# A change to a kernel

A Trainium2 kernel in raw Bass. Each change is traced through the code before it is run; then its result is given, and at the end why.

## The inputs

From the reference program:

~~~python
D_MODEL = 1024
BATCH = 1
SEQ = 512
DEPTH = 2
DEC_BATCH = 1
DEC_SEQ = 64
PAST_LEN = 256
CHUNK = 64
QBLK = 128
HEAD_DIM = 64
N_HEADS = D_MODEL // 128
BRANCH_W = N_HEADS * HEAD_DIM
N_BRANCH = 3
N_IDX = 4
IDX_DIM = 64
TOPK_MAX = 256
ROT_DIM = HEAD_DIM // 4
ROPE_THETA = 500000.0
D_FF = ((8 * D_MODEL // 3 + 255) // 256) * 256
CONV_W = 3
FORGET_BIAS = 2.0
EPS = 1e-6
NEG = -1e30
IN_SIZES = (BRANCH_W, HEAD_DIM, HEAD_DIM, N_IDX * IDX_DIM, IDX_DIM, N_IDX,
            BRANCH_W, BRANCH_W, BRANCH_W,
            BRANCH_W, BRANCH_W, BRANCH_W, N_HEADS)
IN_W = sum(IN_SIZES)
kernel_name = 'hybrid_stream_encoder_dsa_stickbreak_fox_step'
_drawn_inputs = setup_inputs
def setup_inputs(seed: int = 0) -> dict:
    key = jax.random.key(seed)
    ks = jax.random.split(key, 24)
    f32 = jnp.float32
    nrm = lambda k, shape, scale=1.0: scale * jax.random.normal(k, shape, f32)
    F2 = 2 * D_FF
    return {
        'x_prompt': nrm(ks[0], (BATCH, SEQ, D_MODEL)),
        'x_sample': nrm(ks[1], (DEC_BATCH, DEC_SEQ, D_MODEL)),
        'cache_a_k': nrm(ks[2], (DEPTH, DEC_BATCH, PAST_LEN, HEAD_DIM)),
        'cache_a_v': nrm(ks[3], (DEPTH, DEC_BATCH, PAST_LEN, HEAD_DIM)),
        'cache_a_idx_k': nrm(ks[4], (DEPTH, DEC_BATCH, PAST_LEN, IDX_DIM)),
        'cache_b_k': nrm(ks[5], (DEPTH, DEC_BATCH, PAST_LEN, N_HEADS, HEAD_DIM)),
        'cache_b_v': nrm(ks[6], (DEPTH, DEC_BATCH, PAST_LEN, N_HEADS, HEAD_DIM)),
        'cache_c_k': nrm(ks[7], (DEPTH, DEC_BATCH, PAST_LEN, N_HEADS, HEAD_DIM)),
        'cache_c_v': nrm(ks[8], (DEPTH, DEC_BATCH, PAST_LEN, N_HEADS, HEAD_DIM)),
        'cache_c_logf': jax.nn.log_sigmoid(FORGET_BIAS + nrm(ks[9], (DEPTH, DEC_BATCH, PAST_LEN, N_HEADS))),
        'state_ffn_conv': nrm(ks[10], (DEPTH, DEC_BATCH, CONV_W - 1, F2)),
        'norm_mix': 1.0 + nrm(ks[11], (DEPTH, D_MODEL), 0.02),
        'w_in': nrm(ks[12], (DEPTH, D_MODEL, IN_W), D_MODEL ** -0.5),
        'b_f': FORGET_BIAS + nrm(ks[13], (DEPTH, N_HEADS), 0.5),
        'w_branch': nrm(ks[14], (DEPTH, N_BRANCH, BRANCH_W, D_MODEL), BRANCH_W ** -0.5),
        'w_gate': nrm(ks[15], (DEPTH, D_MODEL, N_BRANCH * D_MODEL), D_MODEL ** -0.5),
        'w_out': nrm(ks[16], (DEPTH, D_MODEL, D_MODEL), D_MODEL ** -0.5),
        'norm_ffn': 1.0 + nrm(ks[17], (DEPTH, D_MODEL), 0.02),
        'w_up': nrm(ks[18], (DEPTH, D_MODEL, F2), D_MODEL ** -0.5),
        'conv_w': nrm(ks[19], (DEPTH, CONV_W, F2), CONV_W ** -0.5),
        'conv_b': nrm(ks[20], (DEPTH, F2), 0.02),
        'w_down': nrm(ks[21], (DEPTH, D_FF, D_MODEL), D_FF ** -0.5),
        'norm_final': 1.0 + nrm(ks[22], (D_MODEL,), 0.02),
    }
def setup_inputs(seed=0):
    import zlib
    import numpy as np
    out = dict(_drawn_inputs(seed))
    spreads = {}
    factors = {}
    for name, (base, spread) in spreads.items():
        noise = np.random.default_rng([zlib.crc32(name.encode()), seed]).standard_normal(out[name].shape)
        drawn = base * np.exp(spread * noise) if base else spread * noise
        out[name] = __import__('jax').numpy.asarray(drawn.astype(out[name].dtype))
    for name, factor in factors.items():
        out[name] = (out[name] * factor).astype(out[name].dtype)
    return out
~~~

## The kernel

This version passes the check below. Parts that the changes do not touch are left out, as marked.

~~~python
from contextlib import ExitStack
import concourse.bass as bass
from concourse import mybir
F32 = mybir.dt.float32
F32R = mybir.dt.float32r
BF16 = mybir.dt.bfloat16
ALU = mybir.AluOpType
ACT = mybir.ActivationFunctionType
AX_X = mybir.AxisListType.X
P = 128
D_MODEL = 1024
KD = D_MODEL // P
# ... lines 13 to 15 left out
T = TP + TS
HALF = T // 2
PAST = 256
KEYS = T + PAST
HD = 64
HEADS = 8
# ... lines 22 to 31 left out
ROT = 16
# ... lines 33 to 35 left out
B, C, A = 0, 1, 2
# ... lines 37 to 48 left out
RAW_SLOTS = 2
# ... lines 50 to 71 left out
PAIRS = HEADS // 2
# ... lines 73 to 75 left out
SP_Z, SP_S, SP_X = 1024, (1280, 1408, 1792), 1920
STAGE = ((0, 1024), (1024, 2048), (2048, 2560), (2560, 2944))
I_SEG = ((0, 512, 640), (1024, 384, 256), (1792, 256, 0))
# ... lines 79 to 84 left out
def encoder(nc, xT, w, const, masks, par, ki_past, v_past, bc_k_past, bc_v_past, lf_past,
            y, o_ki, o_k, o_v, o_av, o_lf, o_conv):
    with ExitStack() as ctx:
        def sb(name, shape, dt=F32):
            return ctx.enter_context(nc.sbuf_tensor(name, shape, dt))
        def shared(*groups):
            made, size = [], 0
            for group in groups:
                with ExitStack() as stage:
                    made += [stage.enter_context(nc.sbuf_tensor(n, s, d)) for n, s, d in group]
                words = 0
                for _, s, d in group:
                    n = 1
                    for m in s[1:]:
                        n *= m
                    words += n // 2 if d == BF16 else n
                size = max(size, words)
            sb(groups[0][0][0] + "_space", [P, size])
            return made
        x = sb("x", [P, KD, T])
        xh = sb("xh", [P, KD, T], F32R)
        xl = sb("xl", [P, KD, T], F32R)
        q, k, v, g, _, oh, _, ol, ah, al = shared(
            [("q", [P, 4, T], F32), ("k", [P, 4, KEYS], F32), ("v", [P, 7, HEADS * HD], F32),
             ("g", [P, KD, T], F32)],
# ... lines 110 to 124 stand in the diff
            [("before_xp", [P, 2944 + 2 * T], F32), ("xp", [P, KD, 2 * TS], F32R)])
        scores = sb("scores", [P, 1152])
        scores_s = sb("scores_s", [P, PAST + TS])
        top8 = sb("top8", [P, 4, 8])
        raw = [sb(f"raw{i}", [P, 1024]) for i in range(RAW_SLOTS)]
# ... lines 130 to 134 left out
        cf, _, tri = shared(
# ... lines 136 to 152 left out
        clf, one8, nf = zf[0:HEADS, 4 * T:4 * T + PAST], zf[0:HEADS, 2600:2600 + TP], zf[0:HEADS, 3136:3136 + KEYS]
        part16 = zf[0:HEADS, 4 * T:4 * T + KEYS // 2].bitcast(BF16)
        dbank = [ctx.enter_context(nc.psum_tensor(f"d{i}", [P, 1024], F32)) for i in range(2)]
        ab = ctx.enter_context(nc.psum_tensor("ab", [P, 4, 512], F32))
        dv = [d[:, 512 - HALF:512 + HALF] for d in dbank]
        dhalf = [[d[:, 512 - HALF:512], d[:, 512:512 + HALF]] for d in dbank]
        norm_out = [ab[:, 0, 512 - HALF:512], ab[:, 1, 0:HALF]]
        norm_both = ab[:].rearrange("p a b -> p (a b)")[:, 512 - HALF:512 + HALF]
        iq1_out = [ab[:, 2, 512 - HALF:512], ab[:, 3, 0:HALF]]
        iq1_both = ab[:].rearrange("p a b -> p (a b)")[:, 1536 - HALF:1536 + HALF]
        turned_small = ab[:, 0, 0:5 * TURNED]
        def sem(name):
            return ctx.enter_context(nc.semaphore(name))
        carrier = sem("carrier")
        s_x = [sem(f"s_x{j}") for j in range(KD)]
        s_par, s_const, s_masks, s_bf = sem("s_par"), sem("s_const"), sem("s_masks"), sem("s_bf")
        s_taps, first_chunk, prescaled = sem("s_taps"), sem("first_chunk"), sem("prescaled")
        s_angles, past_k2 = sem("s_angles"), sem("past_k2")
        landed = [sem(f"landed{i}") for i in range(RAW_SLOTS)]
        high_done, low_done, chunks = sem("high_done"), sem("low_done"), sem("chunks")
        dfree = [sem("dfree0"), sem("dfree1")]
        shifted, norms, acc_ready, lns, rstd_ready, iq1_taken, xh_ready = map(sem, (
            "shifted", "norms", "acc_ready", "lns", "rstd_ready", "iq1_taken", "xh_ready"))
        xl_ready = [sem("xl_even"), sem("xl_odd")]
        first_squares, last_square, last_sum = sem("first_squares"), sem("last_square"), sem("last_sum")
        first_half, last_x, samples_paired = sem("first_half"), sem("last_x"), sem("samples_paired")
        roped = sem("roped")
        past_i, past_b, past_c = sem("past_i"), sem("past_b"), sem("past_c")
        v_taken, v_ready, small_turned, small_taken = sem("v_taken"), sem("v_ready"), sem("small_turned"), sem("small_taken")
        logf_mm, ly_ready, lt_ready, logf_ready, fparts_ready = map(sem, (
            "logf_mm", "ly_ready", "lt_ready", "logf_ready", "fparts_ready"))
# ... lines 184 to 189 stand in the diff
        z_ready, gate_lns, gate_subs = sem("z_ready"), sem("gate_lns"), sem("gate_subs")
        hb_ready, taps, conv_done, silu_done, act_ready, ah_ready, al_ready = map(sem, (
            "hb_ready", "taps", "conv_done", "silu_done", "act_ready", "ah_ready", "al_ready"))
        st_ki, st_k, st_v, st_small, st_lf, st_conv, st_y = map(sem, (
            "st_ki", "st_k", "st_v", "st_small", "st_lf", "st_conv", "st_y"))
        layer_stored = sem("layer_stored")
        conv_rows, y_ready = sem("conv_rows"), sem("y_ready")
        dve_steps, act_steps, pool_steps = sem("dve_steps"), sem("act_steps"), sem("pool_steps")
# ... lines 198 to 217 left out
        ntri, none = tri[:, 0:P], tri[:, P:2 * P]
# ... lines 219 to 230 left out
        block = ctx.enter_context(nc.Block())
        @block.sync
        def _(sp):
# ... lines 234 to 244 stand in the diff
                sp.dma_start(raw[u % 2][:], w[u]).then_inc(landed[u % 2], 16)
                if u == 2:
                    sp.dma_start(w1[:, 0:M_END], masks).then_inc(s_masks, 16)
                if u == 3:
                    for a, rows in in_rows(const[:, C_COS:C_END]):
                        sp.dma_start(cf[a:a + 8, C_COS:C_END], rows).then_inc(s_angles, 16)
                if u == 7:
                    sp.dma_start(pr[:, R_CW:R_END], par[:, R_CW:R_END]).then_inc(s_taps, 16)
                if u % UNITS == 5:
                    l = u // UNITS
                    if l:
                        sp.wait_ge(idx_added, l * 8)
                    for a, rows in in_rows(ki_past[l:l + 1].rearrange("a p t n -> (a p) t n")):
                        sp.dma_start(k2[a:a + 8, :, T:KEYS], rows).then_inc(past_k2, 16)
                if u % UNITS == 9:
                    l = u // UNITS
                    sp.wait_ge(roped, l * 8 + 1)
# ... lines 262 to 272 stand in the diff
            n = [0]
            def square(j):
                if j == 0:
                    pool.tensor_tensor(sumsq[:], x[:, 0, :], x[:, 0, :], ALU.mult).then_inc(pool_steps, 1)
# ... lines 277 to 280 left out
                pool.tensor_tensor(sq[:], x[:, j, :], x[:, j, :], ALU.mult).then_inc(pool_steps, 1)
                n[0] += 1
                pool.wait_ge(pool_steps, n[0])
                pool.tensor_tensor(sumsq[:], sumsq[:], sq[:], ALU.add).then_inc(pool_steps, 1)
                n[0] += 1
            def low_z(l, kk):
                pool.wait_ge(xh_ready, (l * 3 + 1) * KD + kk + 1)
                pool.tensor_tensor(xl[:, kk, :], z[:, kk, :], xh[:, kk, :].bitcast(F32), ALU.subtract).then_inc(xl_ready[1], 1)
            for l in range(LAYERS):
# ... lines 290 to 294 left out
                for m in (B, C):
# ... lines 296 to 301 left out
                    pool.dma_start(ov[:, 0:TP, :].rearrange("a (t p) n -> (a p) t n", p=P), v[:, 0:4, :]).then_inc(st_v, 16)
                    pool.dma_start(ov[:, TP:T, :].rearrange("a p n -> (a p) n"), v[0:TS, 4, :]).then_inc(st_v, 16)
                    if m == B:
                        for p in range(PAIRS):
# ... lines 306 to 311 stand in the diff
                    wait_taken(pool, l, D_OUT + j)
                    square(j)
                pool.wait_ge(pool_steps, n[0])
                pool.sem_inc(acc_ready, 1)
                for f in range(2):
                    with pool.Fori(0, FH) as i:
                        pool.wait_ge(ah_ready, l * FT + f * FH + i + 1)
                        pool.tensor_tensor(al[:, bass.ds(i, 1), :].rearrange("p a n -> p (a n)"), at[:],
                                           ah[:, bass.ds(i, 1), :].rearrange("p a n -> p (a n)").bitcast(F32),
                                           ALU.subtract).then_inc(al_ready, 1)
# ... lines 322 to 337 left out
        def _(act):
            steps = [0]
            split = [0]
            def high_parts(l, upto, at_chunk=None):
                while split[0] <= upto:
                    c = split[0]
                    high_part(l * CHUNKS, l * (UNITS // 2), c)
# ... lines 345 to 353 stand in the diff
                if v_ + in_half in TURNED_UNITS:
                    act.activation(as_turned(wh[:, c % SPLIT_SLOTS, :], 0), as_stored(stored, 0), ACT.Copy)
                    act.activation(as_turned(wh[:, c % SPLIT_SLOTS, :], 1), as_stored(stored, 1), ACT.Copy).then_inc(high_done, 1)
                else:
                    act.activation(wh[:, c % SPLIT_SLOTS, :], stored, ACT.Copy).then_inc(high_done, 1)
            def shift(tile, half):
                for a in range(0, P, 32):
                    b = a + 32 if a % 64 == 0 else a - 32
                    ins = act.activation(half[a:a + 32, :], tile[b:b + 32, :], ACT.Copy)
                ins.then_inc(shifted, 1)
            def rsqrt_of(count, part=slice(0, T)):
                act.wait_ge(norms, count)
                act.activation(rstd[:, part], norm_both[:, part], ACT.Ln, bias=eps[:], scale=1.0 / D_MODEL).then_inc(lns, 1)
                act.wait_ge(lns, count)
                act.activation(rstd[:, part], rstd[:, part], ACT.Exp, scale=-0.5).then_inc(rstd_ready, 1)
            def round_x(kk, gain):
                act.activation(xh[:, kk, :], x[:, kk, :], ACT.Copy, scale=gain).then_inc(xh_ready, 1)
            def round_z(l, kk):
                act.wait_ge(z_ready, l * KD + kk + 1)
                act.activation(xh[:, kk, :], z[:, kk, :], ACT.Copy).then_inc(xh_ready, 1)
            def gate_ln(l, m, h):
                wait_taken(act, l, D_G[m] + 2 * h)
                part = tmp[:]
                act.activation(part, g[:, h, :], ACT.Abs).then_inc(act_steps, 1)
                steps[0] += 1
                act.wait_ge(act_steps, l * ACT_STRIDE + steps[0])
                act.activation(part, part, ACT.Exp, scale=-1.0).then_inc(act_steps, 1)
                steps[0] += 1
                act.wait_ge(act_steps, l * ACT_STRIDE + steps[0])
                act.activation(part, part, ACT.Ln, bias=1.0).then_inc(gate_lns, 1)
            def gate_exp(l, m, h):
                act.wait_ge(gate_subs, l * 24 + 8 * m + h + 1)
                act.activation(g[:, h, :], g[:, h, :], ACT.Exp).then_inc(gates_ready, 1)
            act.preload_act_table_set("natural_log_exp_and_others")
            act.wait_ge(s_par, 16)
# ... lines 389 to 396 stand in the diff
                act.activation(z[:, kk, :] if kk else sumsq[:], x[:, kk, :], ACT.Square).then_inc(first_squares, 1)
                if kk in (4, 5):
                    high_part(0, 0, kk)
            for l in range(LAYERS):
# ... lines 401 to 417 left out
                act.dma_start(k[:, :, T:KEYS], bc_k_past[2 * l:2 * l + 1].rearrange("a p t n -> (a p) t n")).then_inc(past_b, 16)
# ... lines 419 to 428 left out
                for m in (B, C, A):
                    if m == C:
                        act.wait_ge(chunks, chunks_done(l, 2 * U_BR[B] + KD))
                        act.dma_start(k[:, :, T:KEYS], bc_k_past[2 * l + 1:2 * l + 2].rearrange("a p t n -> (a p) t n")).then_inc(past_c, 16)
# ... lines 433 to 435 left out
                    if m == B:
                        for pair in range(2):
                            for s in range(4):
# ... lines 439 to 443 left out
                                if s < 3:
                                    a, n, _ = I_SEG[s]
# ... lines 446 to 448 left out
                                else:
                                    act.activation(w1[:, I_SAMPLES:I_SAMPLES + PAST + TS], ab[:, 2, 0:PAST + TS], ACT.Relu).then_inc(relus, 1)
# ... lines 451 to 462 left out
                    for p in range(PAIRS):
                        cg = 2 * U_G[m] + 4 * p
                        if m == B:
                            t3 = l * 3 * PAIRS + 3 * p
                            at_step = {}
                            def soft_abs(s):
                                act.wait_ge(zs, t3 + s + 1)
                                a, b = YZX[s]
                                act.activation(w1[:, a:b], slot_of(m, s), ACT.Abs).then_inc(act_steps, 1)
                                steps[0] += 1
                                at_step[s] = steps[0]
                            def soft_exp(s):
                                act.wait_ge(act_steps, here + at_step[s])
                                a, b = YZX[s]
                                act.activation(w1[:, a:b], w1[:, a:b], ACT.Exp, scale=-1.0).then_inc(act_steps, 1)
                                steps[0] += 1
                                at_step[s] = steps[0]
                            def soft_ln(s):
                                act.wait_ge(act_steps, here + at_step[s])
                                a, b = YZX[s]
                                act.activation(w1[:, a:b], w1[:, a:b], ACT.Ln, bias=1.0).then_inc(soft, 1)
                            def weigh(s):
                                act.wait_ge(sufs, t3 + s + 1)
                                if p:
                                    act.wait_ge(pvs, l * 3 * PAIRS + p)
                                a, b = YZX[s]
                                act.activation(w2[:, a:b], slot_of(m, s), ACT.Exp).then_inc(atts, 1)
                            if p:
                                high_parts(l, cg + 3)
                            for n_, step_ in enumerate((soft_abs, soft_exp, soft_ln)):
# ... lines 493 to 500 left out
                            soft_abs(2)
                            soft_exp(2)
                            soft_ln(2)
# ... lines 504 to 509 stand in the diff
                            gate_exp(l, m, 2 * p)
                            weigh(2)
                            high_parts(l, cg + 6)
                            continue
                        first_pair = m == C and p == 0
                        t4 = l * 8 * PAIRS + 4 * (PAIRS * (m - C if m == C else 1) + p)
# ... lines 516 to 538 left out
                        def turn_step(s):
                            act.wait_ge(turned, t4 + s + 1)
                            if s == 0:
                                act.wait_ge(pvs, l * 3 * PAIRS + PAIRS * m + p)
                            a, b = STAGE[s]
                            o = 512 if s == 3 else 0
                            act.activation(w2[:, a:b], dbank[1 - gate_bank(m)][:, o:o + b - a], ACT.Copy).then_inc(pts, 1)
# ... lines 546 to 598 left out
                def silu(f, i):
                    act.wait_ge(conv_done, START + 2 * (l * FT + f * FH + i) + 1)
                    act.activation(cv[:, 0, :], cv[:, 0, :], ACT.Silu).then_inc(silu_done, 1)
                def round_a(f, i):
                    act.wait_ge(act_ready, START + l * FT + f * FH + i + 1)
                    act.activation(ah[:, bass.ds(i, 1), :].rearrange("p a n -> p (a n)"), at[:], ACT.Copy).then_inc(ah_ready, 1)
# ... lines 605 to 611 left out
                if l == 0:
                    act.wait_ge(s_taps, 16)
# ... lines 614 to 634 left out
            def prescale(half, j):
                part = slice(HALF * half, HALF * half + HALF)
                act.activation(z[:, j, part], x[:, j, part], ACT.Copy, scale=pr[:, R_GE + j:R_GE + j + 1]).then_inc(prescaled, 1)
# ... lines 638 to 641 left out
            for half in range(2):
# ... lines 643 to 645 left out
                act.wait_ge(last_x, half + 1)
# ... lines 647 to 649 left out
        def _(dve):
# ... lines 651 to 656 left out
            def settle():
                dve.wait_ge(dve_steps, base[0] + steps[0])
            def low_part(before, c, in_half=0):
                dve.wait_ge(high_done, before + c + 1)
                stored = raw[(c // 2) % 2][:, (c % 2) * 512:(c % 2) * 512 + 512]
                highs, lows = wh[:, c % SPLIT_SLOTS, :].bitcast(F32), wl[:, c % SPLIT_SLOTS, :]
                if c // 2 + in_half in TURNED_UNITS:
                    dve.tensor_tensor(as_turned(lows, 0), as_stored(stored, 0), as_turned(highs, 0), ALU.subtract)
                    dve.tensor_tensor(as_turned(lows, 1), as_stored(stored, 1), as_turned(highs, 1), ALU.subtract).then_inc(low_done, 1)
                else:
                    dve.tensor_tensor(lows, stored, highs, ALU.subtract).then_inc(low_done, 1)
# ... lines 668 to 687 left out
            def rope(l, n, tile, half):
                dve.wait_ge(shifted, l * 7 + n + 1)
                step(dve.tensor_tensor(tile, tile, cf[:, C_COS:C_COS + T], ALU.mult))
                step(dve.tensor_tensor(half, half, cf[:, C_SIN:C_SIN + T], ALU.mult))
                settle()
                dve.tensor_tensor(tile, tile, half, ALU.add).then_inc(roped, 1)
            def plus(l, p, s):
                dve.wait_ge(soft, (l * PAIRS + p) * 3 + s + 1)
# ... lines 696 to 698 left out
            def sums_of(l, p):
                plus(l, p, 0)
                dve.tensor_copy(hi[:, 0:1024], w1[:, 0:1024]).then_inc(sp_his, 1)
# ... lines 702 to 704 left out
                dve.tensor_tensor(lo[:, 1024:1920], w1[:, 1024:1920], hi[:, 1024:1920].bitcast(F32), ALU.subtract).then_inc(sp_los, 1)
            def stage_of(l, m, p, s):
                return l * 8 * PAIRS + 4 * (PAIRS * (0 if m == C else 1) + p) + s + 1
            def max_step(l, m, p, s):
                dve.wait_ge(ss, stage_of(l, m, p, s))
                if s == 0:
                    last = dve.reduce_max(nm[:, 0:2], ab[:, 0:2, :], AX_X, negate=True)
                elif s == 1:
                    dve.reduce_max(nm[:, 2:4], ab[:, 2:4, 0:128], AX_X, negate=True)
                    last = dve.reduce_max(nm[:, 4:6], ab[:, 2:4, 128:512], AX_X, negate=True)
                elif s == 2:
                    last = dve.reduce_max(nm[:, 6:8], ab[:, 0:2, 0:256], AX_X, negate=True)
                else:
                    last = dve.reduce_max(nm[:, 8:9], ab[:, 2, 0:384], AX_X, negate=True)
                last.then_inc(maxes, 1)
            def scale_step(l, m, p, s):
                dve.wait_ge(exps, stage_of(l, m, p, s))
                c0, c1 = ((0, 2), (2, 6), (6, 8), (8, 9))[s]
                step(dve.reciprocal(ri[:, c0:c1], rs[:, c0:c1]))
                settle()
                for i in range(2):
                    a = STAGE[s][0]
                    if s == 0:
                        a += 512 * i
                        last = dve.tensor_scalar(w1[:, a:a + 512], w1[:, a:a + 512], ri[:, i:i + 1], None, ALU.mult)
                    elif s == 1:
                        a += 512 * i
                        dve.tensor_scalar(w1[:, a:a + 128], w1[:, a:a + 128], ri[:, 2 + i:3 + i], None, ALU.mult)
                        last = dve.tensor_scalar(w1[:, a + 128:a + 512], w1[:, a + 128:a + 512], ri[:, 4 + i:5 + i], None, ALU.mult)
                    elif s == 2:
                        a += 256 * i
                        last = dve.tensor_scalar(w1[:, a:a + 256], w1[:, a:a + 256], ri[:, 6 + i:7 + i], None, ALU.mult)
                    elif i == 0:
                        last = dve.tensor_scalar(w1[:, a:a + 384], w1[:, a:a + 384], ri[:, 8:9], None, ALU.mult)
                last.then_inc(scaled, 1)
            def split_high(p):
                dve.tensor_copy(oh[:, p, :], q[:, p, :]).then_inc(oh_ready, 1)
            def split_low(l, m, p):
                dve.wait_ge(oh_ready, l * 12 + 4 * m + p + 1)
                dve.tensor_tensor(ol[:, p, :], q[:, p, :], oh[:, p, :].bitcast(F32), ALU.subtract).then_inc(ol_ready, 1)
            def take_output(l, m, p):
                dve.wait_ge(pvs, l * 3 * PAIRS + PAIRS * m + p + 1)
                dve.tensor_copy(q[:, p, :], o_bank(m)).then_inc(o_ready, 1)
                return l * 3 * PAIRS + PAIRS * m + p + 1
# ... lines 749 to 751 left out
            def gate_sub(l, m, h):
                dve.wait_ge(gate_lns, l * 24 + 8 * m + h + 1)
                dve.scalar_tensor_tensor(g[:, h, :], g[:, h, :], 0.0, tmp[:], ALU.min, ALU.subtract).then_inc(gate_subs, 1)
            step(dve.memset(fparts[:], 0.0))
            step(dve.memset(eps[:], EPS))
            step(dve.memset(av[64:P, 4, :], 0.0))
            settle()
# ... lines 759 to 766 stand in the diff
                dve.wait_ge(first_squares, kk + 1)
                settle()
                step(dve.tensor_tensor(sumsq[:], sumsq[:], z[:, kk, :], ALU.add))
                if kk in (4, 5):
                    low_part(0, kk)
            settle()
            dve.sem_inc(acc_ready, 1)
            first = steps[0]
            def pair_samples():
                dve.tensor_copy(xp[:, :, 0:TS], xh[:, :, TP:T].bitcast(F32))
                dve.tensor_copy(xp[:, :, TS:2 * TS], xl[:, :, TP:T].bitcast(F32)).then_inc(samples_paired, 1)
            def constants():
# ... lines 779 to 783 left out
                dve.tensor_copy(cb[:], w1[:, 0:M_END]).then_inc(s_bf, 1)
            for l in range(LAYERS):
# ... lines 786 to 796 left out
                dve.scalar_tensor_tensor(iq[:, 1, :], iq1_both, 0.125, rstd[:], ALU.mult, ALU.mult).then_inc(iq1_taken, 1)
# ... lines 798 to 813 left out
                for r, row in enumerate(ROWS):
# ... lines 815 to 819 left out
                for s in range(2):
                    for r in range(2):
                        ins = dve.tensor_copy(k2[64 * r:64 * r + 64, s, 0:T], z[64 * s:64 * s + 64, 7, :])
                ins.then_inc(roped, 1)
                low_parts(l, 11)
                rope(l, 1, iq[:, 0, :], scores[:, 0:T])
# ... lines 826 to 836 stand in the diff
                step(dve.scalar_tensor_tensor(spf, ly, 0.0, lt, ALU.max, ALU.add))
                settle()
                dve.tensor_scalar(lfo, spf, -1.0, None, ALU.mult).then_inc(logf_ready, 1)
                take_query(l, B, 1)
                low_parts(l, 15)
                def forget_sums():
                    dve.wait_ge(past_i, 32 * (l + 1))
                    step(dve.tensor_tensor_scan(nf[:, 0:TP], one8, spf[:, 0:TP], 0.0, ALU.mult, ALU.add))
                    step(dve.tensor_tensor_scan(nf[:, T:KEYS], one8[:, 0:PAST], clf, 0.0, ALU.mult, ALU.subtract))
                    settle()
                    step(dve.tensor_tensor_scan(nf[:, TP:T], one8[:, 0:TS], spf[:, TP:T], nf[:, KEYS - 1:KEYS], ALU.mult, ALU.add))
                    settle()
# ... lines 849 to 857 left out
                def index_adds(pair, s):
                    dve.wait_ge(relus, l * 8 + 4 * pair + s + 1)
                    for i in range(2 if s < 3 else 1):
# ... lines 861 to 865 left out
                        if pair or i:
                            dve.wait_ge(idx_added, l * 14 + (7 * pair + I_ADDS[s] - 1 if i else I_ADDS[s]))
                            dve.scalar_tensor_tensor(dst, src, wt, dst, ALU.mult, ALU.add).then_inc(idx_added, 1)
                        else:
                            dve.tensor_scalar(dst, src, wt, None, ALU.mult).then_inc(idx_added, 1)
                for m in (B, C, A):
                    for j in range(2 if m == B else 0, 4):
# ... lines 873 to 884 left out
                        if m == C and j == 0:
                            pair_samples()
                        low_parts(l, 2 * U_Q[m] + 2 * j + 5)
                        if m == A and j:
                            rope(l, 2 + j, q[:, j - 1, :], scores[:, T * ((j - 1) % 2):T * ((j - 1) % 2) + T])
                        if m == A and j == 2:
                            max_step(l, m, 0, 0)
                    if m == B:
                        dve.wait_ge(idx_added, l * 14 + 14)
                        step(dve.tensor_copy(w1[0:TS, 0:PAST + TS], scores_s[TS:P, :]))
                        settle()
# ... lines 896 to 901 stand in the diff
                        step(dve.memset(chosen[0:TS, 1344:1408], NEG))
                        settle()
                    if m != A:
                        for n in range(7):
# ... lines 906 to 916 left out
                        dve.scalar_tensor_tensor(v[0:TS, 4, :], values[0:TS, 0:512], rt[0:TS, 5:6], v[0:TS, 4, :], ALU.mult, ALU.add).then_inc(dfree[D_V[m] % 2], 1)
# ... lines 918 to 952 left out
                    for p in range(PAIRS):
                        cg = 2 * U_G[m] + 4 * p
                        if m == B:
# ... lines 956 to 960 left out
                                sums_of(l, p)
                            if p:
                                gate_sub(l, m, 2 * p - 1)
                            gate_take(l, m, 2 * p)
# ... lines 965 to 971 stand in the diff
                            if p == PAIRS - 1:
                                dve.wait_ge(st_k, 16 * (2 * l + m + 1))
                                for o in range(p):
                                    split_high(o)
                            top_round(2 * p)
                            if p < PAIRS - 1:
# ... lines 978 to 980 left out
                        if p:
                            max_step(l, m, p, 0)
# ... lines 983 to 989 left out
                        if p or m == A:
                            scale_step(l, m, p, 1)
# ... lines 992 to 997 left out
                        if m == C:
                            top_round(8 + 2 * p)
                        low_parts(l, cg + 4)
# ... lines 1001 to 1010 stand in the diff
                                top_round(9 + 2 * p)
                            else:
                                dve.wait_ge(st_k, 16 * (2 * l + m + 1))
                                for o in range(p):
# ... lines 1015 to 1018 left out
                    o = take_output(l, m, PAIRS - 1)
                    dve.wait_ge(o_ready, o)
                    split_high(PAIRS - 1)
# ... lines 1022 to 1056 left out
                for j in range(KD):
# ... lines 1058 to 1063 left out
                    dve.tensor_tensor(x[:, j, :], x[:, j, :], dv[d % 2], ALU.add).then_inc(dfree[d % 2], 1)
# ... lines 1065 to 1072 left out
                dve.tensor_tensor(sumsq[:], sumsq[:], tmp[:], ALU.add).then_inc(last_sum, 1)
# ... lines 1074 to 1078 left out
                if l == 0:
                    dve.wait_ge(s_taps, 16)
                def ffn_low(f, i, c):
                    low_part(l * CHUNKS + f * (2 * U_HALF) + 4 * i, 2 * U_UP + 4 + c)
                def take_up(f, i, s):
# ... lines 1084 to 1088 left out
                    dve.tensor_tensor(hb[:, s, 516:580], hv[:, 512:576], rstd[:, 512:576], ALU.mult).then_inc(hb_ready, 1)
# ... lines 1090 to 1092 left out
                def convolve(f, i, s):
# ... lines 1094 to 1096 left out
                    dve.scalar_tensor_tensor(cv[:, s, :], hb[:, s, 1:T + 3], pr[:, bass.ds(R_CW + CONV * row + 1, 1)],
                                             cv[:, s, :], ALU.mult, ALU.add).then_inc(dve_steps, 1)
                    dve.wait_ge(dve_steps, now + 1)
                    dve.scalar_tensor_tensor(cv[:, s, :], hb[:, s, 0:T + 2], pr[:, bass.ds(R_CW + CONV * row, 1)],
                                             cv[:, s, :], ALU.mult, ALU.add).then_inc(conv_done, 1)
                for f in range(2):
                    with dve.Fori(0, FH) as i:
# ... lines 1104 to 1116 left out
                        dve.tensor_tensor(at[:, TP:T], cv[:, 0, TP + 2:T + 2], cv[:, 1, TP + 2:T + 2], ALU.mult).then_inc(act_ready, 1)
                    last = f and l == LAYERS - 1
                    for j in range(KD - last):
# ... lines 1120 to 1128 left out
                        dve.tensor_tensor(x[:, j, :], x[:, j, :], dv[d % 2], ALU.add).then_inc(dfree[d % 2], 1)
# ... lines 1130 to 1136 left out
            def end_half(half):
                part = slice(HALF * half, HALF * half + HALF)
                dve.tensor_tensor(x[:, KD - 1, part], x[:, KD - 1, part], dv[(D_DOWN + KD - 1) % 2][:, part], ALU.add).then_inc(last_x, 1)
                dve.wait_ge(last_x, half + 1)
                dve.tensor_tensor(tmp[:, part], x[:, KD - 1, part], x[:, KD - 1, part], ALU.mult).then_inc(last_sum, 1)
            def final(half, a, b):
                part = slice(HALF * half, HALF * half + HALF)
                dve.wait_ge(prescaled, KD * half + b)
                root = rstd[:, part].unsqueeze(1).broadcast_to((P, b - a, HALF))
                dve.tensor_tensor(z[:, a:b, part], z[:, a:b, part], root, ALU.mult).then_inc(y_ready, 1)
# ... lines 1147 to 1159 left out
        def _(pe):
# ... lines 1161 to 1179 left out
            def norm_sum(count):
# ... lines 1181 to 1185 left out
                sum_half(1, sumsq).then_inc(norms, 1)
# ... lines 1187 to 1197 left out
            def gate_blocks(l, m, h, blocks):
                d = gate_bank(m)
                for kk in blocks:
                    if kk == 0:
                        pe.wait_ge(dfree[d], freed(l, D_G[m] + 2 * h))
                    c, n = 2 * U_G[m] + 2 * h + kk // 4, kk % 4
                    if n == 0:
                        pe.wait_ge(low_done, l * CHUNKS + c + 1)
                    hi_w, lo_w = wh[:, c % SPLIT_SLOTS, n * P:n * P + P], wl[:, c % SPLIT_SLOTS, n * P:n * P + P]
                    for w_, r_, first, last in ((hi_w, xh, True, False), (hi_w, xl, False, False), (lo_w, xh, False, True)):
                        for half in range(2):
                            ins = pe.matmul(dhalf[d][half], w_, r_[:, kk, HALF * half:HALF * half + HALF],
                                            start=first and kk == 0, stop=last and kk == KD - 1)
                    if n == 3:
                        ins.then_inc(chunks, 1)
            def branch_first(l, m):
# ... lines 1214 to 1232 left out
                pe.wait_ge(o_ready, l * 3 * PAIRS + PAIRS * m + PAIRS)
# ... lines 1234 to 1255 left out
            for l in range(LAYERS):
# ... lines 1257 to 1306 left out
                for m in (B, C, A):
                    spare = dbank[1 - gate_bank(m)]
                    def val(h, t):
                        return av[:, t, :] if m == A else v[:, t, h * HD:(h + 1) * HD]
                    if m == B:
# ... lines 1312 to 1322 left out
                        def logits_z(p):
# ... lines 1324 to 1329 left out
                            pe.matmul(sample_at[0], identb, sample_mask2, start=False, stop=False, skip_group_check=True).then_inc(zs, 1)
# ... lines 1331 to 1336 left out
                        def sums_y():
                            for i in range(2):
                                for part, last in ((hi, False), (lo, True)):
# ... lines 1340 to 1342 left out
                                    pe.matmul(ab[:, i, 256:384], none, sp3, start=False, stop=last, skip_group_check=True)
                                    ins = pe.matmul(ab[:, i, 384:512], ntri, sp3, start=False, stop=last, skip_group_check=True)
                            ins.then_inc(sufs, 1)
                        def sums_z():
                            for part, last in ((hi, False), (lo, True)):
                                for i in range(2):
                                    pe.matmul(ab[:, 2 + i, 0:256], ntri, part[:, SP_Z + 512 * i:SP_Z + 512 * i + 256], start=False, stop=False, skip_group_check=True)
                                    pe.matmul(ab[:, 2 + i, P:256], none, part[:, 512 * i + 384:512 * i + 512], start=False, stop=last, skip_group_check=True)
                                for j, after in enumerate(((), (2, 0), (0,))):
                                    ins = pe.matmul(sample_at[j], ntri, part[:, SP_S[j]:SP_S[j] + P], start=False, stop=last and not after, skip_group_check=True)
                                    for u in after:
                                        ins = pe.matmul(sample_at[j], none, part[:, SP_S[u]:SP_S[u] + P], start=False, stop=last and u == 0, skip_group_check=True)
# ... lines 1355 to 1365 stand in the diff
                                for i in range(2):
                                    ins = pe.matmul(spare[:, 512 * i:512 * i + 512], ntri, part[:, 512 * i:512 * i + 512], start=False, stop=last, skip_group_check=True)
                            ins.then_inc(sufs, 1)
                        def values(p):
                            for t in range(4):
                                n = TP - t * P
                                for i, r in enumerate(ROWS):
                                    a = (SP_X + 512 * i, 512 * i, SP_Z + 512 * i, 512 * i + 384)[t]
                                    pe.matmul(spare[r, t * P:TP], val(2 * p + i, t), w2[:, a:a + n], start=t == 0, stop=t == 3, skip_group_check=True)
                            for j in range(3):
                                for i, r in enumerate(ROWS):
# ... lines 1377 to 1404 left out
                        for p in range(PAIRS):
# ... lines 1406 to 1413 left out
                            else:
# ... lines 1415 to 1420 left out
                                gate_blocks(l, m, 2 * p, range(0, 4))
                                pe.wait_ge(o_ready, l * 3 * PAIRS + p)
                                logits_x(p)
                                gate_blocks(l, m, 2 * p, range(4, 8))
                            pe.wait_ge(sp_los_pool, b + 1)
# ... lines 1426 to 1434 stand in the diff
                        pe.wait_ge(atts, l * 3 * PAIRS + 3 * PAIRS)
                        values(PAIRS - 1)
                    else:
                        base4 = l * 8 * PAIRS + 4 * PAIRS * (0 if m == C else 1)
                        def keys(r, p):
                            return k2[r, 0, :] if m == A else k[r, p, :]
                        def bias(out, h, t, n):
                            if m == A:
                                c0 = (0, 128, 384, 768)[t]
                                return pe.matmul(out, identb, chosen[:, c0:c0 + n], start=False, stop=True, skip_group_check=True)
                            pe.matmul(out, cb[:, M_SEL + h * P:M_SEL + (h + 1) * P], fparts[:, 0:n], start=False, stop=False, skip_group_check=True)
                            return pe.matmul(out[:, n - P:n], identb, cb[:, M_CA:M_CA + P], start=False, stop=True, skip_group_check=True)
# ... lines 1447 to 1470 left out
                        def scores_samples(p):
# ... lines 1472 to 1474 left out
                            if m == A:
                                pe.matmul(ab[:, 2, 0:384], ident2, chosen[:, 1280:1664], start=False, stop=True, skip_group_check=True).then_inc(ss, 1)
# ... lines 1477 to 1480 left out
                            pe.matmul(ab[:, 2, 0:P], ident2, cb[:, M_CAN:M_CAN + P], start=False, stop=True, skip_group_check=True).then_inc(ss, 1)
# ... lines 1482 to 1500 left out
                        if m == C:
# ... lines 1502 to 1508 left out
                            for j in (2, 3):
                                wait_taken(pe, l, D_Q[C] + j)
                            wait_taken(pe, l, D_K[C])
# ... lines 1512 to 1525 left out
                        for p in range(PAIRS):
# ... lines 1527 to 1529 left out
                            if p:
                                pe.wait_ge(o_ready, l * 3 * PAIRS + PAIRS * m + p)
# ... lines 1532 to 1608 left out
def _constants(np):
# ... lines 1610 to 1615 left out
    half = ROT // 2
# ... lines 1617 to 1663 left out
        for m, kk, vv in ((B, bk, bv), (C, ck, cvv)):
# ... lines 1665 to 1704 left out
    ins = {
        "xT": xs.T.reshape(KD, P, T).transpose(1, 0, 2),
        "w": _stream(np, *map(f, (w_in, w_branch, w_gate, w_out, w_up, w_down))),
        "const": const,
        "masks": masks,
        "par": par,
# ... lines 1711 to 1729 left out
    yy, ki, kk, vv, avv, lf, cs = (r[f"out_{n}"] for n in outs)
    yy = yy.transpose(2, 1, 0).reshape(T, D_MODEL)
    ki = ki.transpose(0, 2, 1)
    kk = kk.reshape(LAYERS, 2, P, 4, T).transpose(1, 0, 4, 3, 2).reshape(2, LAYERS, T, HEADS, HD)
# ... lines 1734 to 1739 left out
~~~

## The check

Each version is built for the chip and then run in the instruction-level simulator with its race detector on. The run must end, and the outputs must be finite and agree with the reference within bounds. A version can fail by a data race, a semaphore race, a deadlock, NaN or inf, wrong values, a read of memory that it has not written, or a refusal by the build. The simulator fills memory that was never written with NaN and refuses most reads of bytes that still belong to an earlier tile. The race detector takes semaphore waits and drains, with what follows from them, as order. Queue order serves between TensorE's matmuls and transposes, except in the row-tile case below; on another engine it does not order a compute instruction's write after an earlier compute instruction's read, whatever the distance. It also counts as data races, when nothing orders them, two engines on one PSUM bank and 32-partition quadrant, reads included; two matmuls from different row tiles of one tiling mode into one bank and quadrant; and two Pool instructions in which different Q7 cores both read or both write the same 16 partitions, the cores being counted from each operand's start partition. A wait on an engine's compute instruction covers its earlier compute instructions. Most reads of SBUF or PSUM bytes last written under another tensor's name are refused, padding included.

## Change 1, to the kernel above

~~~diff
--- before.py
+++ after.py
@@ -110,15 +110,17 @@
             [("over_q", [P, 4 * T], F32), ("oh", [P, 4, T], F32R), ("rest_of_k", [P, 4 * PAST], F32),
              ("ol", [P, 4, T], F32R)],
             [("ah", [P, FH, T], F32R), ("al", [P, FH, T], F32R)])
-        k2, _, chosen = shared(
+        k2, _, r1h, _, chosen = shared(
             [("k2", [P, 2, KEYS], F32)],
+            [("under_r1h", [P, KEYS], F32), ("r1h", [P, 2, 384], F32R)],
             [("over_k2", [P, KEYS], F32), ("chosen", [P, 1664], BF16)])
         av = sb("av", [P, 7, HD])
         z, hi, lo, sample_q = shared(
             [("z", [P, KD, T], F32)],
             [("hi", [P, 1920], F32R), ("lo", [P, 1920], F32R), ("sample_q", [P, PAIRS, 2 * TS], F32)])
-        w1, w2, _, iq, sq, sumsq, hb, cv, at, _, hx, _, xp = shared(
+        w1, w2, r1l, _, iq, sq, sumsq, hb, cv, at, _, hx, _, xp = shared(
             [("w1", [P, 2944], F32), ("w2", [P, 2944], F32)],
+            [("r1l", [P, 2, 512], F32R)],
             [("over_w1", [P, 2944], F32), ("iq", [P, 2, T], F32), ("sq", [P, T], F32), ("sumsq", [P, T], F32)],
             [("hb", [P, 2, T + 4], F32), ("cv", [P, 2, T + 2], F32), ("at", [P, T], F32)],
             [("before_hx", [P, 2944 + 1920], F32), ("hx", [P, 1024], F32R)],
@@ -184,6 +186,7 @@
         dots, relus, idx_added, chosen_ready = map(sem, ("dots", "relus", "idx_added", "chosen_ready"))
         zs, soft, sp_his, sp_los, sp_los_pool, late, sufs, atts = map(sem, (
             "zs", "soft", "sp_his", "sp_los", "sp_los_pool", "late", "sufs", "atts"))
+        r1_sums, r1_highs, r1_lows = sem("r1_sums"), sem("r1_highs"), sem("r1_lows")
         sample_apart, sp_hxs = sem("sample_apart"), sem("sp_hxs")
         ss, maxes, exps, scaled, turned, pts = map(sem, ("ss", "maxes", "exps", "scaled", "turned", "pts"))
         pvs, o_ready, oh_ready, ol_ready, gates_ready = map(sem, ("pvs", "o_ready", "oh_ready", "ol_ready", "gates_ready"))
@@ -234,11 +237,12 @@
             sp.dma_start(pr[:, 0:R_CW], par[:, 0:R_CW]).then_inc(s_par, 16)
             sp.dma_start(x[:, 0, :], xT[:, 0, :]).then_inc(s_x[0], 16)
             sp.dma_start(raw[0][:, 0:512], w[0][:, 0:512]).then_inc(first_chunk, 16)
-            sp.dma_start(x[:, 1, :], xT[:, 1, :]).then_inc(s_x[1], 16)
-            sp.dma_start(raw[0][:, 512:1024], w[0][:, 512:1024]).then_inc(landed[0], 16)
-            for j in range(2, KD):
+            for j in range(1, KD):
                 sp.dma_start(x[:, j, :], xT[:, j, :]).then_inc(s_x[j], 16)
-            sp.dma_start(raw[1][:], w[1]).then_inc(landed[1], 16)
+                if j == 3:
+                    sp.dma_start(raw[0][:, 512:1024], w[0][:, 512:1024]).then_inc(landed[0], 16)
+            sp.dma_start(raw[1][:, 0:512], w[1][:, 0:512]).then_inc(first_chunk, 16)
+            sp.dma_start(raw[1][:, 512:1024], w[1][:, 512:1024]).then_inc(landed[1], 16)
             sp.dma_start(cf[:, 0:C_COS], const[:, 0:C_COS]).then_inc(s_const, 16)
             for u in range(2, LAYERS * UNITS):
                 sp.wait_ge(low_done, 2 * u - 2)
@@ -262,11 +266,11 @@
                     for a, rows in in_rows(o_ki[l:l + 1].rearrange("a p n -> (a p) n")):
                         sp.dma_start(rows, ki[a:a + 8]).then_inc(st_ki, 16)
             for half in range(2):
-                for j in range(KD):
-                    sp.wait_ge(y_ready, 3 * half + j // 3 + 1)
+                for n, (i, j) in enumerate(((0, 3), (3, 6), (6, KD))):
+                    sp.wait_ge(y_ready, 3 * half + n + 1)
                     a = HALF * half
-                    sp.dma_start(y[:, j, a:a + HALF], z[:, j, a:a + HALF]).then_inc(st_y, 16)
-            sp.wait_ge(st_y, 32 * KD)
+                    sp.dma_start(y[:, i:j, a:a + HALF], z[:, i:j, a:a + HALF]).then_inc(st_y, 16)
+            sp.wait_ge(st_y, 16 * 6)
             sp.wait_ge(st_ki, 256 * LAYERS)
         @block.gpsimd
         def _(pool):
@@ -306,6 +310,15 @@
                             pool.wait_ge(sp_his, l * PAIRS + p + 1)
                             pool.tensor_tensor(lo[:, 0:1024], w1[:, 0:1024], hi[:, 0:1024].bitcast(F32),
                                                ALU.subtract).then_inc(sp_los_pool, 1)
+                            b = l * PAIRS + p
+                            sp = w1[:, 0:2048].rearrange("p (s i n) -> p s i n", s=2, i=2)
+                            pool.wait_ge(sp_los_pool, b + 1)
+                            pool.tensor_tensor(sp[:, 0, :, 256:384], sp[:, 0, :, 256:384], sp[:, 0, :, 384:512], ALU.add).then_inc(r1_sums, 1)
+                            pool.wait_ge(sp_los, 2 * b + 1)
+                            pool.wait_ge(r1_sums, 2 * b + 1)
+                            pool.tensor_tensor(sp[:, 0, :, 128:384], sp[:, 0, :, 128:384], sp[:, 1, :, 0:256], ALU.add).then_inc(r1_sums, 1)
+                            pool.wait_ge(r1_highs, b + 1)
+                            pool.tensor_tensor(r1l[:, :, 0:384], sp[:, 0, :, 0:384], r1h[:].bitcast(F32), ALU.subtract).then_inc(r1_lows, 1)
                 for kk in range(1, KD, 2):
                     low_z(l, kk)
                 for j in range(KD - 1):
@@ -345,9 +358,9 @@
                     split[0] += 1
             def high_part(before, units_before, c, in_half=0):
                 v_ = c // 2
-                if c == 0:
-                    act.wait_ge(first_chunk, 16)
-                elif c % 2 == 0 or c == 1:
+                if c in (0, 2):
+                    act.wait_ge(first_chunk, 8 * c + 16)
+                elif c % 2 == 0 or c in (1, 3):
                     act.wait_ge(landed[v_ % 2], 16 * (units_before + v_ // 2 + 1))
                 act.wait_ge(chunks, before + c + 1)
                 stored = raw[v_ % 2][:, (c % 2) * 512:(c % 2) * 512 + 512]
@@ -389,8 +402,8 @@
             for kk in range(KD):
                 act.wait_ge(s_x[kk], 16)
                 round_x(kk, pr[:, R_GM + kk:R_GM + kk + 1])
-                if kk in (0, 2):
-                    high_part(0, 0, kk // 2)
+                if kk in (0, 3):
+                    high_part(0, 0, kk // 3)
             high_part(0, 0, 2)
             high_part(0, 0, 3)
             for kk in range(KD):
@@ -504,6 +517,8 @@
                             if p:
                                 gate_exp(l, m, 2 * p - 1)
                             high_parts(l, cg + 5)
+                            act.wait_ge(r1_sums, 2 * (l * PAIRS + p) + 2)
+                            act.activation(r1h[:], w1[:, 0:1024].rearrange("p (i n) -> p i n", i=2)[:, :, 0:384], ACT.Copy).then_inc(r1_highs, 1)
                             gate_ln(l, m, 2 * p)
                             weigh(0)
                             weigh(1)
@@ -759,8 +774,8 @@
             dve.wait_ge(s_par, 16)
             for kk in range(KD):
                 low_x(0, 0, kk, pr[:, R_GM + kk:R_GM + kk + 1])
-                if kk in (0, 2):
-                    low_part(0, kk // 2)
+                if kk in (0, 3):
+                    low_part(0, kk // 3)
             low_part(0, 2)
             low_part(0, 3)
             for kk in range(1, KD):
@@ -826,11 +841,11 @@
                 low_parts(l, 12)
                 take_query(l, B, 0)
                 low_parts(l, 13)
-                rope(l, 2, iq[:, 1, :], scores[:, T:2 * T])
                 dve.wait_ge(logf_mm, l + 1)
                 bias = pr[0:HEADS, R_BF + l:R_BF + l + 1]
                 dve.tensor_scalar(z[0:HEADS, 0, 0:TP], ab[0:HEADS, 1, :], bias, -1.0, ALU.add, ALU.mult)
                 dve.tensor_scalar(z[0:HEADS, 0, TP:T], ab[0:HEADS, 2, 0:TS], bias, -1.0, ALU.add, ALU.mult).then_inc(ly_ready, 1)
+                rope(l, 2, iq[:, 1, :], scores[:, T:2 * T])
                 step(dve.memset(one8, 1.0))
                 low_parts(l, 14)
                 dve.wait_ge(lt_ready, l + 1)
@@ -896,6 +911,8 @@
                         step(dve.tensor_tensor(scores_s[0:TS, :], scores_s[0:TS, :], w1[0:TS, 0:PAST + TS], ALU.add))
                         for end in (256, 640, 1152):
                             step(dve.memset(scores[0:64, end - 64:end], NEG))
+                        settle()
+                    if m == C:
                         step(dve.memset(chosen[:], 0.0))
                         settle()
                         step(dve.memset(chosen[0:64, 64:128], NEG))
@@ -965,7 +982,8 @@
                             plus(l, p, 2)
                             dve.tensor_copy(hx[:], w1[:, SP_X:SP_X + 1024]).then_inc(sp_hxs, 1)
                             low_parts(l, cg + 4)
-                            dve.wait_ge(late, l * PAIRS + p + 1)
+                            dve.wait_ge(sufs, 3 * (l * PAIRS + p) + 2)
+                            dve.wait_ge(sp_hxs, l * PAIRS + p + 1)
                             dve.tensor_tensor(lo[:, 0:1024], w1[:, SP_X:SP_X + 1024], hx[:].bitcast(F32), ALU.subtract).then_inc(sp_los, 1)
                             gate_sub(l, m, 2 * p)
                             low_parts(l, cg + 5)
@@ -1001,10 +1019,10 @@
                         max_step(l, m, p, 2)
                         scale_step(l, m, p, 2)
                         gate_take(l, m, 2 * p)
+                        max_step(l, m, p, 3)
+                        scale_step(l, m, p, 3)
                         if m == A and p == 0:
                             rope(l, 6, q[:, 3, :], scores[:, T:2 * T])
-                        max_step(l, m, p, 3)
-                        scale_step(l, m, p, 3)
                         low_parts(l, cg + 5)
                         if m == C:
                             if p < PAIRS - 1:
@@ -1355,11 +1373,8 @@
                             ins.then_inc(sufs, 1)
                         def later_x():
                             for i in range(2):
-                                for part in (hi, lo):
-                                    o = spare[:, 512 * i:512 * i + 512]
-                                    pe.matmul(o[:, P:512], none, part[:, 512 * i:512 * i + 384], start=False, stop=False, skip_group_check=True)
-                                    pe.matmul(o[:, 2 * P:512], none, part[:, SP_Z + 512 * i:SP_Z + 512 * i + 256], start=False, stop=False, skip_group_check=True)
-                                    ins = pe.matmul(o[:, 3 * P:512], none, part[:, 512 * i + 384:512 * i + 512], start=False, stop=False, skip_group_check=True)
+                                for part in (r1h, r1l):
+                                    ins = pe.matmul(spare[:, 512 * i + P:512 * i + 512], none, part[:, i, 0:384], start=False, stop=False, skip_group_check=True)
                             ins.then_inc(late, 1)
                         def sums_x():
                             for part, last in ((hx, False), (lo, True)):
@@ -1426,9 +1441,10 @@
                             pe.wait_ge(sp_los, 2 * b + 1)
                             sums_y()
                             sums_z()
+                            gate_blocks(l, m, 2 * p + 1, range(0, 3))
                             pe.wait_ge(sp_hxs, b + 1)
+                            pe.wait_ge(r1_lows, b + 1)
                             later_x()
-                            gate_blocks(l, m, 2 * p + 1, range(0, 3))
                             pe.wait_ge(sp_los, 2 * b + 2)
                             sums_x()
                             gate_blocks(l, m, 2 * p + 1, range(3, 8))
~~~

### Trace

1. Hunks in order.
 - Tensors: `r1h` [P,2,384] F32R enters the `k2` space at word 832 (KEYS = 832), and `r1l` [P,2,512] F32R enters the `w1` space at word 0.
 - Semaphores: `r1_sums`, `r1_highs`, `r1_lows` are added.
 - SP prologue: the loads are reordered, and `raw[1]` is split in two halves, the first on `first_chunk`, the second on `landed[1]`.
 - SP tail: the `y` stores are grouped, six DMAs on `st_y`.
 - Pool: two in-place sums in `w1`, then `r1l`.
 - ACT `high_part`: c 0 and 2 wait on `first_chunk`. The prologue places chunk 1 at kk 3, and the ACT pair loop gains the `r1h` copy.
 - DVE: chunk 1 at kk 3; `rope(l, 2, ...)` later; `chosen` memsets moved from B to C; `late` replaced by `sufs` and `sp_hxs`; `rope(l, 6, ...)` later.
 - PE: `later_x` on `r1h`/`r1l`, issued after `gate_blocks(..., range(0, 3))`.

2. Space and names. `k2` holds 2·832 = 1664 words. The `r1h` group takes 832 + 768 = 1600, and the `r1l` group 1024 against 5888. Neither space grows. `r1l` lies on `w1[:, 0:1024]`, and with row stride 512 it matches `sp[:, 0]` address for address. The Pool subtract therefore reads and writes the same elements at the same positions, which is elementwise in place. PE reads only `part[:, i, 0:384]`, which Pool has written under `r1l`. No refusal follows.

3. Semaphore values at the start. SP issues `raw[0][:, 0:512] ... then_inc(first_chunk, 16)`, then seven loads of `x` with the second half of `raw[0]` among them, then `raw[1][:, 0:512] ... then_inc(first_chunk, 16)`. No `sp.wait_ge` stands between them. Both DMAs can be in flight, and both count on `first_chunk`. ACT waits `act.wait_ge(first_chunk, 8 * c + 16)`: 16 at c = 0, 32 at c = 2.
 The wait for 32 needs every increment and is sound. Can the wait for 16 be met without all of `raw[0][:, 0:512]`? Eight partial increments of the first DMA and eight of the second make 16. The Trainium skill page on DMA bandwidth and descriptors says that completion is not FIFO per issuing engine, and that two DMAs in flight on one semaphore let a wait pass before the earlier one has landed. On HWDGE a DMA can also post increments before its data. So the issue distance does not order them.

4. Does another wait repair this? ACT has also waited `s_x[0]` before chunk 0, which concerns only `x[:, 0, :]`. `act.wait_ge(chunks, before + c + 1)` concerns the weight slot and says nothing about the load. SP does not wait for ACT before the second `first_chunk` DMA; its first printed wait on this path is `sp.wait_ge(low_done, 2 * u - 2)` at u = 2. Before the change only one DMA incremented `first_chunk`. The later `landed` loads are held back: u = 2 waits for `low_done` 2, so both chunks of unit 0 have been read before `landed[0]` rises again. The x loads have one semaphore each. The wait for 16 is therefore open to different increments, which is the check's semaphore race. It does not close.

5. c = 3 takes `c in (1, 3)` and waits `landed[1]` ≥ 16, which only the second half of `raw[1]` raises before u = 3. SP's u = 3 load waits `low_done` 4. This half is sound. Which c layer 1 starts from is set in lines left out; a c of 2 there would lack its landing wait, but that cannot be judged.

6. The `y` stores: `y_ready` 3·half + n + 1 with n = 0, 1, 2 covers rows 0–2, 3–5 and 6–7. `st_y` is read only at 16·6 = 96, the total. Sound, provided the `final` calls use these groups; their calls are left out.

7. Pool sums. Write Y for `sp[:, 0]` and Z for `sp[:, 1]`. Formerly `later_x` added Y[0:384] from output column 128, Z[0:256] from 256 and Y[384:512] from 384. Now Y[256:384] gains Y[384:512], and Y[128:384] gains Z[0:256]. Columns 0:384 land at 128:512, so the sums agree. Z is `w1[1024:1280]` and `w1[1536:1792]`, as `SP_Z + 512 * i` gives.
 Order: DVE's copy of `w1[:, 0:1024]` into `hi` is covered by `sp_his`, and Pool's own `lo` read by `sp_los_pool`. Z is covered by `sp_los` 2b + 1, the first sum by `r1_sums` 2b + 1, ACT's read by `r1_highs`. `lo[:, 1024:1920]` reads no changed column.

8. Next overwrite of `r1l`: `soft_abs(0)` of the next pair waits `zs`. The PE loop body ends with `gate_blocks(l, m, 2 * p + 1, range(3, 8))`, so that pair's logits follow `later_x` on PE. TensorE matmuls complete in order, so the new write of `w1` waits for these reads.

9. `lo[:, 0:1024]` is rewritten by DVE after `sufs` 3b + 2. The increments per pair come from `sums_y`, `sums_z`, `sums_x` in that order, so 3b + 2 covers both older reads of `lo`. `later_x` no longer reads `hi` or `lo`. `sp_hxs` orders the DVE's own read of `hx`. Dropping `late` is safe.

10. `r1h` overlies `k2[:, 1, :]` and `chosen`. ACT's relus follow PE's dots, so the index reads of `k2` precede the copy. `chosen` is memset in C after `take_output(l, B, 3)`, which waits `pvs` and so follows PE's last `later_x`. PE's wait on `r1_lows` brings in ACT and Pool too. The A pass reads `chosen` under its own name.

11. Deadlock. PE waits `r1_lows`, which needs ACT past `high_parts(l, cg + 5)`. That needs a weight slot freed by a chunk. Before `later_x`, chunks up to cg + 1 are complete, since `range(0, 3)` stops before `n == 3`. Whether this suffices depends on `SPLIT_SLOTS` and the starting value of `chunks`, both left out. A cycle cannot be asserted.

12. The two rope moves keep `roped` and `shifted` counts in the same order. `ly_ready` comes earlier and frees ACT earlier. For `rope(l, 6, ...)` the PE waits before the sample scores are left out, so no cycle is shown. The new matmuls are 384 columns inside one bank of `spare`, and Pool touches SBUF only.

13. Ranking. The first fault is at the very start: `first_chunk` is raised by two DMAs that nothing orders, and chunk 0 waits on half of their total. It is in the program on every schedule and is met before the pair loop with its unseen slot count. The aliasing and arithmetic of the new sums close. The forecast is a semaphore race on `first_chunk`. The doubt is whether the detector regards two loads of one queue as ordered.

Verdict before the run: it fails with a semaphore race (chance of passing: 24 in 100).

### Result

The version failed with a semaphore race.

~~~text
SemaphoreRace: SP (I-63) increments semaphore 114:first_chunk from 16 to 32 and is not ordered after Activation (I-1102)'s wait for it >= 16, which can be met by SP (I-54) (incremented it to 16) and also by this update: on hardware the wait may pass after either.
~~~

## Trying a fix

Steps 3 and 4 found it: SP's I-63, the `raw[1][:, 0:512]` load, lifts `first_chunk` from 16 to 32 unordered with Activation's I-1102, the wait for 16 meant for I-54. Each half load needs its own semaphore; delaying SP would undo the early load.

~~~diff
--- before.py
+++ after.py
@@ -170,4 +170,5 @@
         s_par, s_const, s_masks, s_bf = sem("s_par"), sem("s_const"), sem("s_masks"), sem("s_bf")
         s_taps, first_chunk, prescaled = sem("s_taps"), sem("first_chunk"), sem("prescaled")
+        third_chunk = sem("third_chunk")
         s_angles, past_k2 = sem("s_angles"), sem("past_k2")
         landed = [sem(f"landed{i}") for i in range(RAW_SLOTS)]
@@ -242,5 +243,5 @@
                 if j == 3:
                     sp.dma_start(raw[0][:, 512:1024], w[0][:, 512:1024]).then_inc(landed[0], 16)
-            sp.dma_start(raw[1][:, 0:512], w[1][:, 0:512]).then_inc(first_chunk, 16)
+            sp.dma_start(raw[1][:, 0:512], w[1][:, 0:512]).then_inc(third_chunk, 16)
             sp.dma_start(raw[1][:, 512:1024], w[1][:, 512:1024]).then_inc(landed[1], 16)
             sp.dma_start(cf[:, 0:C_COS], const[:, 0:C_COS]).then_inc(s_const, 16)
@@ -360,5 +361,5 @@
                 v_ = c // 2
                 if c in (0, 2):
-                    act.wait_ge(first_chunk, 8 * c + 16)
+                    act.wait_ge(third_chunk if c else first_chunk, 16)
                 elif c % 2 == 0 or c in (1, 3):
                     act.wait_ge(landed[v_ % 2], 16 * (units_before + v_ // 2 + 1))
~~~

Each of the two semaphores is raised by one DMA only, so each wait for 16 needs all of its own load. `landed[1]` keeps its counts, since u = 3 waits for `low_done`. The patch costs one more semaphore. A fault hidden behind the first remains possible: the slot count behind `high_parts(l, cg + 5)` and the waits around the moved ropes are left out. The printed waits of the new sums close, so a pass is more likely. Chance of passing: 74 in 100.

The patched version passed the check.

The run confirms that one semaphore per half load removes the race and that nothing behind it fails in the check; the version was not run on a chip. The patch cures the fault: each wait for 16 now needs the whole of its own load. It adds no SP wait, keeps all other parts of change 1 and costs one semaphore. The forecast's doubts about the slot count and the moved ropes rested on left-out lines and did not come true.

## Why change 1 failed

The rule is that an increment which a wait did not count races with it when the wait can also be met by this increment and it is ordered neither after the wait nor after the increments that the wait counted. The check applies it, and its message names the wait and the two updates. Before the change one printed load raised `first_chunk`, and chunk 2 waited on `landed[1]`, which protected both waits.

On a chip the fault is real by the Trainium skill's page on DMA bandwidth and descriptors. A DMA's 16 engines finish independently, completion is not FIFO per issuing engine, and shared increments from two DMAs in flight can pass a wait before the earlier one has landed. ACT could then round weights of chunk 0 that have not arrived. The loads issued between do not order the two.

The trace in hindsight. Steps 3 and 4 decided the case, and both hold: the first found the shared count, the second closed the possible rescues.

The closing doubt, whether two loads of one queue count as ordered, is settled by the message: they do not. The patched version keeps every other part of change 1 and passes, so step 11's possible slot cycle, step 5's chunk 2 in layer 1, step 6's `final` groups and step 12's rope moves bring no failure in the check.

Steps 5, 6, 11 and 12 said that they rested on left-out lines. Step 8 also leaned on an unprinted place for the next pair's logits without saying so.

To carry over. When a second DMA raises a semaphore that already has a wait below the new total, check that its increment is ordered after that wait or after the increments that the wait counts; queue position does not count as that order.
